# A change to a kernel

A Trainium2 kernel in Tile. Each change is traced through the code before it is run; then its result is given, and at the end why.

## The inputs

From the reference program:

~~~python
D_MODEL = 1024
BATCH = 1
SEQ = 256
DEPTH = 1
EPS = 1e-6
CONV_WIDTH = D_MODEL
CONV_K = 3
GDN_HEADS = 8
GDN_DK = 128
GDN_DV = 128
GDN_CONV_K = 4
GDN_CHUNK = 64
GDN_QK = GDN_HEADS * GDN_DK
GDN_VW = GDN_HEADS * GDN_DV
D_FF = 256 * ((8 * D_MODEL // 3 + 255) // 256)
FFN_CONV_K = 3
IN_SPLITS = (CONV_WIDTH, CONV_WIDTH, CONV_WIDTH, GDN_QK, GDN_QK, GDN_VW, GDN_VW, GDN_HEADS, GDN_HEADS, D_MODEL, D_MODEL)
IN_WIDTH = sum(IN_SPLITS)
ATT_GROUPS = ((128, 1), (512, 4), (2048, 16))
ATT_HEADS_PER_GROUP = 4
ATT_HEADS = ATT_HEADS_PER_GROUP * len(ATT_GROUPS)
ATT_HEAD_DIM = 128
ATT_BLOCK = 128
ATT_W = ATT_HEADS * ATT_HEAD_DIM
ATT_OUT_W = ATT_HEADS_PER_GROUP * ATT_HEAD_DIM
RET_HEADS = 4
RET_QK_DIM = D_MODEL // RET_HEADS
RET_V_DIM = 2 * D_MODEL // RET_HEADS
RET_QK_W = RET_HEADS * RET_QK_DIM
RET_V_W = RET_HEADS * RET_V_DIM
RET_CHUNK = 128
D_FF_2 = 4 * D_MODEL
IN_W = sum(IN_SPLITS_2)
_drawn_inputs = setup_inputs
def setup_inputs(seed=0):
    out = dict(first_inputs(seed))
    for name, value in second_inputs(seed + 1).items():
        if name != "x":
            out[name + "_2"] = value
    return out
def setup_inputs(seed=0):
    import zlib
    import numpy as np
    out = dict(_drawn_inputs(seed))
    spreads = {}
    factors = {'gdn_norm_g': 7.382,
     'norm_ffn_g': 3.359,
     'norm1_g_2': 3.732,
     'q_norm_g_2': 8.0,
     'k_norm_g_2': 8.0,
     'ret_gn_g_2': 21.916,
     'ret_gn_b_2': 21.526,
     'norm2_g_2': 11.662}
    for name, (base, spread) in spreads.items():
        noise = np.random.default_rng([zlib.crc32(name.encode()), seed]).standard_normal(out[name].shape)
        drawn = base * np.exp(spread * noise) if base else spread * noise
        out[name] = jnp.asarray(drawn.astype(out[name].dtype))
    for name, factor in factors.items():
        out[name] = (out[name] * factor).astype(out[name].dtype)
    return out
~~~

## The kernel

This version passes the check below. Parts that the changes do not touch are left out, as marked.

~~~python
import numpy as np
import concourse.bass as bass
import concourse.tile as tile
from concourse import mybir
F32 = mybir.dt.float32
F32R = mybir.dt.float32r
I32 = mybir.dt.int32
AF = mybir.ActivationFunctionType
ALU = mybir.AluOpType
PSUM = bass.MemoryType.PSUM
MUL, ADD, SUB = ALU.mult, ALU.add, ALU.subtract
EPS = 1e-6
T = 256
D = 1024
RAW_BUFS = 3
N_BUCKETS = 14
HL_BUFS = 3
# ... lines 18 to 26 stand in the diff
        self.halves, self.cols, self.delay, self.start = halves, cols, delay, start
def constants():
    p = np.arange(128)
    ident = np.eye(128, dtype=np.float32)
    tri = (p[:, None] <= p[None, :]).astype(np.float32)
    neg = np.where(p[None, :] >= p[:, None], 0.0, NEG).astype(np.float32)
    lev = []
    for b in (32, 64):
        bi, bj = p[:, None] // b, p[None, :] // b
        lev.append(((bi % 2 == 1) & (bj == bi - 1)).astype(np.float32))
    cst = np.concatenate([ident, tri, neg] + lev + [np.ones((128, 128), np.float32)], axis=1)
# ... lines 38 to 58 left out
def build(tc, A):
    nc = tc.nc
    ACT, DVE, POOL, PE, SP = nc.scalar, nc.vector, nc.gpsimd, nc.tensor, nc.sync
    from contextlib import ExitStack
    ctx = ExitStack()
    with ctx:
        raw_p = ctx.enter_context(tc.tile_pool(name="raw", bufs=RAW_BUFS))
        hl_p = ctx.enter_context(tc.tile_pool(name="hl", bufs=HL_BUFS))
        c_p = ctx.enter_context(tc.tile_pool(name="cst", bufs=1))
        b_p = ctx.enter_context(tc.tile_pool(name="buck", bufs=1))
        t_p = ctx.enter_context(tc.tile_pool(name="tmp", bufs=2))
        m_p = ctx.enter_context(tc.tile_pool(name="mid", bufs=2))
        s_p = ctx.enter_context(tc.tile_pool(name="scr", bufs=1, space=bass.MemoryType.DRAM))
        d_p = ctx.enter_context(tc.tile_pool(name="psd", bufs=4, space=PSUM))
        x_p = ctx.enter_context(tc.tile_pool(name="psx", bufs=4, space=PSUM))
        ctx.enter_context(tc.manual_schedule())
        _build(tc, nc, A, ACT, DVE, POOL, PE, SP, raw_p, hl_p, c_p, b_p, t_p, m_p, s_p, d_p, x_p)
def _build(tc, nc, A, ACT, DVE, POOL, PE, SP, raw_p, hl_p, c_p, b_p, t_p, m_p, s_p, d_p, x_p):
# ... lines 77 to 89 left out
    def free(*ts):
        for t in ts:
            free_tags.insert(0, tag_of.pop(id(t))[0])
    def tmp(tag, shape=(2, 256), dt=F32, bufs=None):
        return t_p.tile([128] + list(shape), dt, tag=tag, name=nm(tag), **({"bufs": bufs} if bufs else {}))
    def cst(name, shape, dt=F32):
        return c_p.tile(list(shape), dt, tag=name, name=name)
    def psx(shape=(512,)):
        t = x_p.tile([128, 512], F32, tag="x", name=nm("x"))
        return shaped(t, shape)
# ... lines 100 to 108 left out
    def act(out, in_, func, **kw):
        ACT.activation(out=out, in_=in_, func=func, **kw)
    def tt(eng, out, a, b, op):
        eng.tensor_tensor(out=out, in0=a, in1=b, op=op)
    def stt(out, in0, scalar, in1, op0, op1):
        DVE.scalar_tensor_tensor(out=out, in0=in0, scalar=scalar, in1=in1, op0=op0, op1=op1)
    def ts(out, in0, s1, op0, s2=None, op1=None):
        if s2 is None:
            DVE.tensor_scalar(out=out, in0=in0, scalar1=s1, scalar2=None, op0=op0)
        else:
            DVE.tensor_scalar(out=out, in0=in0, scalar1=s1, scalar2=s2, op0=op0, op1=op1)
    def f(ap):
        return ap.bitcast(F32)
# ... lines 122 to 129 left out
    def rsqrt(y, v, n, steps=3, dve=False):
        a = tmp(f"nw{n}", (n,))
        DVE.tensor_scalar(out=y.bitcast(I32), in0=v.bitcast(I32), scalar1=-0.5, scalar2=float(0x5F3759DF), op0=MUL, op1=ADD)
        for _ in range(steps):
            if dve:
                tt(DVE, a, y, y, MUL)
                stt(a, a, -0.5, v, MUL, MUL)
                stt(y, a, 1.5, y, ADD, MUL)
                continue
            tt(POOL, a, y, y, MUL)
# ... lines 140 to 151 stand in the diff
    ones = cm[:, 5, :]
    prm = cst("prm", [128, 3, 128])
    gg = cst("ggc", [128, 8])
# ... lines 155 to 175 left out
        (SP, ACT)[i].dma_start(out=x_tm[:, i, :], in_=xr_d[:, i, :])
    SP.dma_start(out=cm[:, 0, :], in_=A["c_mats"][:, 0:128])
# ... lines 178 to 192 left out
    POOL.dma_start(out=pr_rows[44:56, 2, :], in_=A["q_norm_g_2"].rearrange("o f q -> (o f) q"))
    POOL.dma_start(out=pr_rows[56:68, 2, :], in_=A["k_norm_g_2"].rearrange("o f q -> (o f) q"))
# ... lines 195 to 197 left out
    POOL.dma_start(out=adt[:, 0, :], in_=A["gdn_A_log"].rearrange("o h -> (o h)").partition_broadcast(128))
    POOL.dma_start(out=adt[:, 1, :], in_=A["gdn_dt_bias"].rearrange("o h -> (o h)").partition_broadcast(128))
    X = alloc([8, 256], what="X")
    Hh = alloc([8, 256], F32R, "Hh")
    Hl = alloc([8, 256], F32R, "Hl")
    S = {"x": (Hh, Hl)}
    def param_cols(t, n):
        ps = psd((128,))
        PE.transpose(ps[:, 0:n], pr_rows[0:n, t, :], ident[0:n, 0:n])
        act(prm[:, t, 0:n], ps[:, 0:n], AF.Copy)
    def startup():
# ... lines 209 to 213 left out
        ts(ss, ss, 1.0 / D, MUL, EPS, ADD)
        act(r, ss, AF.Sqrt)
        DVE.reciprocal(out=r, in_=r)
        tt(DVE, a, r, r, MUL)
        stt(a, a, -0.5, ss, MUL, MUL)
        stt(r, a, 1.5, r, ADD, MUL)
        for h in range(2):
            hs = slice(512 * h, 512 * h + 512)
            ts(junk[:, 0, hs], x_tm[:, 0, hs], r[:, 0:1], MUL)
            act(junk[:, 1, hs], x_tm[:, 1, hs], AF.Copy, scale=r[:, 1:2])
# ... lines 224 to 231 stand in the diff
                ft = 2 * ft2 + j
                for i in range(2):
                    PE.transpose(ps[:, j, 128 * i:128 * i + 128], junk[:, i, 128 * ft:128 * ft + 128], ident)
            for j in range(2):
                ft = 2 * ft2 + j
                act(Hh[:, ft, :], ps[:, j, :], AF.Copy, scale=g_mix(ft))
# ... lines 238 to 245 stand in the diff
        yield
        param_cols(1, 121)
        param_cols(2, 100)
        tt(POOL, gg, prm[:, 1, 96:104], prm[:, 1, 104:112], MUL)
        for ft2 in range(4):
            yield
            ps = psx((2, 256))
            for j in range(2):
                for i in range(2):
# ... lines 255 to 261 stand in the diff
    def w3(raw, kt, n):
        return raw[:, 0:kt * n].rearrange("p (k n) -> p k n", n=n)
    def load_w(name, k0, kt, c0, n):
        def go(raw):
            src = A[name][k0 * 128:(k0 + kt) * 128, c0:c0 + n] if len(A[name].shape) == 2 else A[name][0, k0 * 128:(k0 + kt) * 128, c0:c0 + n]
            SP.dma_start(out=w3(raw, kt, n), in_=src.rearrange("(k p) n -> p k n", p=128))
        return go
    def three(out, w, wl, xh, xl, first, last):
        PE.matmul(out, lhsT=w, rhs=xh, start=first, stop=False, skip_group_check=True)
        PE.matmul(out, lhsT=w, rhs=xl, start=False, stop=False, skip_group_check=True)
        PE.matmul(out, lhsT=wl, rhs=xh, start=False, stop=last, skip_group_check=True)
    def three_t(out, xh, xl, w, wl, first, last):
        PE.matmul(out, lhsT=xh, rhs=w, start=first, stop=False, skip_group_check=True)
        PE.matmul(out, lhsT=xh, rhs=wl, start=False, stop=False, skip_group_check=True)
        PE.matmul(out, lhsT=xl, rhs=w, start=False, stop=last, skip_group_check=True)
# ... lines 277 to 297 left out
        for half in range(2):
# ... lines 299 to 315 left out
    KQ = [alloc([2, 8, 128], what="KQ") for _ in range(2)]
    V = alloc([8, 256], what="V")
# ... lines 318 to 342 left out
    gd = {}
    def ab_mm(H, L, half):
        ps = psd((256,))
# ... lines 346 to 355 left out
    def gates():
        ps = psx((2, 16))
# ... lines 358 to 361 left out
        bet, xx, na, u, m, s, s2, p, g = (sm(n) for n in ("bet", "sx", "sna", "su", "smx", "ss_", "ss2", "spp", "gg"))
# ... lines 363 to 372 left out
        DVE.reciprocal(out=s, in_=s)
# ... lines 374 to 377 left out
        pts(fl(p), fl(s2), 1.0 / 17, MUL, 1.0 / 15, ADD)
        for k in range(6, -1, -1):
            tt(POOL, fl(p), fl(p), fl(s2), MUL)
            pts(fl(p), fl(p), 1.0 / (2 * k + 1), ADD)
        pts(fl(s), fl(s), -2.0, MUL)
        tt(POOL, fl(p), fl(p), fl(s), MUL)
        tt(POOL, fl(p), fl(p), fl(m), SUB)
        for c in range(2):
            tt(POOL, g[:, c, :], p[:, c, :], nA[:, 0, :], MUL)
        yield
# ... lines 388 to 420 stand in the diff
    def q_ok():
        gd["q_ok"] = True
        return
# ... lines 424 to 430 stand in the diff
        ks = alloc([2, 8, 128], what="ks")
        gd["ks"] = ks
        gd["sums"] = cst("gsum", [128, 2, 2, 8])
        for c in range(2):
            for half in range(2):
                ps = psx((4, 128))
                for i in range(4):
                    PE.transpose(ps[:, i, :], K[c][:, 4 * half + i, :], ident)
                yield
                for i in range(4):
                    h = 4 * half + i
                    jk = tmp("jk", (128,))
# ... lines 443 to 466 stand in the diff
            p1 = psx((4, 128))
            for i in range(4):
                u = 4 * q + i
                c, h = u // 8, u % 8
                PE.matmul(p1[:, i, :], lhsT=K[c][:, h, :], rhs=K[c][:, h, :], start=i == 0, stop=i == 3, skip_group_check=True)
            yield
            sl = slice(4 * q, 4 * q + 4)
            tt(DVE, U[:, sl, :], p1, gam[:, sl, :], MUL)
            tt(POOL, U[:, sl, :], U[:, sl, :], bk2[:, sl].unsqueeze(2).to_broadcast([128, 4, 128]), MUL)
# ... lines 476 to 484 stand in the diff
            (POOL, ACT)[b % 2].dma_start(out=d1[b].rearrange("u r c -> r u c"), in_=U[bs, :, bs])
        ebd = alloc([2, 32, 32], what="ebd")
        blk, eb = ebd[0:64, 0], ebd[0:64, 1]
        POOL.dma_start(out=blk, in_=d1.rearrange("b u r c -> (b u) r c"))
        def subst():
# ... lines 490 to 492 left out
            for _ in range(3):
                yield
            def step(eng, i):
                w = 32 - i
                t = tmp("bt", (256,))[0:64, 0:i * w].rearrange("p (r c) -> p r c", c=w)
                tt(eng, t, blk[:, 0:i, i:i + 1].to_broadcast([64, i, w]), eb[:, i:i + 1, i:32].to_broadcast([64, i, w]), MUL)
                tt(eng, eb[:, 0:i, i:32], eb[:, 0:i, i:32], t, SUB)
# ... lines 500 to 505 left out
            POOL.memset(gd["Em"], 0.0)
# ... lines 507 to 509 left out
            for _ in range(3):
                yield
            for dd, dst in ((d3, gd["Dm"]), (d2, gd["Em"])):
# ... lines 513 to 515 left out
            free(ebd)
            for _ in range(2):
                yield
            gd["sub_ok"] = True
# ... lines 520 to 527 stand in the diff
                for i in range(4):
                    PE.transpose(ps[:, i, :], Q[c][:, 4 * half + i, :], ident)
                yield
                for i in range(4):
                    h = 4 * half + i
                    jk = tmp("jk", (128,))
                    act(jk, ps[:, i, :], AF.Square, accum_out=sums[:, 1, c, h:h + 1])
        AT = alloc([16, 128], what="AT")
        for q in range(4):
            p2 = psx((4, 128))
            for i in range(4):
                u = 4 * q + i
                c, h = u // 8, u % 8
                PE.matmul(p2[:, i, :], lhsT=K[c][:, h, :], rhs=Q[c][:, h, :], start=i == 0, stop=i == 3, skip_group_check=True)
            yield
# ... lines 543 to 554 stand in the diff
            hops += [[(1, q)] for q in range(4)] if lv < 1 else [[(1, 0), (1, 1)], [(1, 2), (1, 3)]]
            for hop in hops:
                got = []
                for st, q in hop:
                    sl = slice(4 * q, 4 * q + 4)
                    ps, pd = psx((4, 128)), None
                    for i in range(4):
                        u = 4 * q + i
                        if st == 0:
                            PE.matmul(ps[:, i, :], lhsT=U[:, u, :], rhs=Dm[:, u, :], start=i == 0, stop=i == 3, skip_group_check=True)
                        else:
                            PE.matmul(ps[:, i, :], lhsT=P[:, u, :], rhs=Em[:, u, :], start=i == 0, stop=i == 3, skip_group_check=True)
                    if st == 1 and lv < 1:
                        pd = psx((4, 128))
                        for i in range(4):
                            u = 4 * q + i
                            PE.matmul(pd[:, i, :], lhsT=Em[:, u, :], rhs=P[:, u, :], start=i == 0, stop=i == 3, skip_group_check=True)
                    got.append((st, sl, ps, pd))
                yield
                for st, sl, ps, pd in got:
                    if st == 0:
                        tt(DVE, P[:, sl, :], ps, lev_m[lv].unsqueeze(1).to_broadcast([128, 4, 128]), MUL)
                    else:
# ... lines 578 to 584 stand in the diff
            yield
        for q in range(4):
            c, half = q // 2, q % 2
            ps = psx((4, 128))
            for i in range(4):
                PE.transpose(ps[:, i, :], ch(V, 4 * half + i, c), ident)
            yield
            for i in range(4):
                u = 4 * q + i
                act(vh[:, u, :], ps[:, i, :], AF.Copy, scale=srk[:, u:u + 1])
        free(V)
        y = alloc([2, 8, 128], what="y")
        o = alloc([16, 128], what="o")
        so = cst("so", [128, 2, 8])
        neg_e = cst("neg_e", [128, 8])
        POOL.tensor_scalar(out=neg_e, in0=gd["eg"][:, 1, :], scalar1=-1.0, scalar2=None, op0=MUL)
        for c in range(2):
# ... lines 602 to 626 left out
            for half in range(2):
                po = psx((4, 128))
# ... lines 629 to 631 left out
                if c == 0:
                    pS = psx((4, 128))
                    for i in range(4):
                        h = 4 * half + i
                        PE.matmul(pS[:, i, :], lhsT=kt0[:, h, :], rhs=y[:, 1, h, :], start=i == 0, stop=i == 3, skip_group_check=True)
                yield
                dst = o[:, 8 * c + 4 * half:8 * c + 4 * half + 4, :]
                if c == 0:
                    DVE.tensor_copy(out=St[:, 4 * half:4 * half + 4, :], in_=pS)
                    act(dst, po, AF.Copy)
                else:
                    tt(DVE, dst, po, qs[:, 4 * half:4 * half + 4, :], ADD)
                for i in range(4):
                    h = 4 * half + i
# ... lines 646 to 652 stand in the diff
        rsqrt(rq, sq, 16)
        POOL.tensor_scalar(out=rqs, in0=rq, scalar1=128 ** -0.5, scalar2=None, op0=MUL)
        yield
        tt(POOL, sof, sof, rqs, MUL)
        tt(POOL, sof, sof, rqs, MUL)
        POOL.tensor_scalar(out=sof, in0=sof, scalar1=1.0 / 128, scalar2=EPS, op0=MUL, op1=ADD)
        yield
        rsqrt(fo, sof, 16)
        tt(POOL, fo, fo, rqs, MUL)
        for h2 in range(4):
# ... lines 663 to 668 stand in the diff
        while "z_ok" not in S:
            yield
        zs = S["zs"]
        for h2 in range(4):
            ps = psx((2, 256))
# ... lines 674 to 677 left out
            t = tmp("w", bufs=W_BUFS)
            sl = slice(2 * h2, 2 * h2 + 2)
            stt(t, ps, g_gdn, zs[:, sl, :], MUL, MUL)
            split_act(Oh[:, sl, :], Ol[:, sl, :], t)
        free(o, zs)
        S["ob"] = (Oh, Ol)
# ... lines 684 to 769 left out
    def yb_evac(p):
        def go(box):
            if p == 0:
                S["mix"] = (alloc([8, 256], F32R, "mxh"), alloc([8, 256], F32R, "mxl"))
            sl = slice(2 * p, 2 * p + 2)
            u = tmp("w", bufs=W_BUFS)
            tt(DVE, u, box[0], S["gb"][:, sl, :], MUL)
# ... lines 777 to 785 stand in the diff
    for p in range(4):
        fm_job("w_b_out", 256 * p, "ob", yb_evac(p))
    nrm = {}
    def sum_cols(tiles):
        n = len(tiles)
        ps = psx((n, 2))
        for a, acc in enumerate(tiles):
            for i in range(2):
                PE.matmul(ps[:, a, i:i + 1], lhsT=acc[:, 128 * i:128 * i + 128], rhs=ones[:, 0:1],
                          start=a + i == 0, stop=a + i == n, skip_group_check=True)
        return ps.rearrange("p a b -> p (a b)")
    def bcast_rows(cols):
        ps = psx((2, 128))
        for i in range(2):
            PE.matmul(ps[:, i, :], lhsT=cols[:, i:i + 1].to_broadcast([128, 128]), rhs=ident, start=i == 0, stop=i == 1,
                      skip_group_check=True)
        return ps.rearrange("p a b -> p (a b)")
    def res_evac(p, key, gcol, out_key):
        def go(box):
# ... lines 805 to 824 left out
            else:
                sq = tmp("w", bufs=W_BUFS)
                act(sq, x[:, sl, :], AF.Square)
                if p < 3:
                    tt(POOL, nrm["acc"], nrm["acc"], sq, ADD)
                    if p == 2:
                        tt(POOL, nrm["acc"][:, 0, :], nrm["acc"][:, 0, :], nrm["acc"][:, 1, :], ADD)
                else:
                    tt(DVE, sq[:, 0, :], sq[:, 0, :], sq[:, 1, :], ADD)
                    tt(DVE, sq[:, 0, :], sq[:, 0, :], nrm["acc"][:, 0, :], ADD)
                    nrm["last"] = sq[:, 0, :]
            if p == 3:
                free(*S[key])
# ... lines 838 to 844 stand in the diff
        v = tmp("sv", (2,))
        ts(v, ps, 1.0 / D, MUL, EPS, ADD)
        r = tmp("sr", (2,))
        rsqrt(r, v, 2, dve=True)
        yield
        ps = bcast_rows(r)
        yield "early"
        S["rb"] = cst("rb", [128, 1, 256])
        act(S["rb"], ps.unsqueeze(1), AF.Copy)
# ... lines 854 to 856 left out
    def up_evac(m, gate):
        def go(box):
# ... lines 859 to 868 left out
            if gate:
                sg = tmp("w", bufs=W_BUFS)
                act(sg, acc, AF.Sigmoid)
                gs = tmp("keep")
# ... lines 873 to 895 left out
    def x2_evac():
# ... lines 897 to 939 left out
            yield
        nrm["sq"] = [q[0][:, 0, :] for q in sqs]
# ... lines 942 to 947 stand in the diff
        ts(v[:, 0:2], ps[:, 0:2], 1.0 / D, MUL, EPS, ADD)
        ts(v[:, 2:4], v[:, 0:2], EPS, MUL)
        stt(v[:, 2:4], ps[:, 2:4], 1.0 / D, v[:, 2:4], MUL, ADD)
        r = cst("r12", [128, 4])
        rsqrt(r, v, 4, dve=True)
# ... lines 953 to 955 left out
        ps = bcast_rows(r[:, 0:2])
        yield
        rb1 = cst("rb1", [128, 256])
        act(rb1, ps, AF.Copy)
        ps = bcast_rows(r[:, 2:4])
        yield
        S["rb"] = cst("rb", [128, 1, 256])
        act(S["rb"], ps.unsqueeze(1), AF.Copy)
# ... lines 964 to 970 stand in the diff
        if 0 < m < 9:
            down_job(m - 1)
    for m in (8, 9, 10):
        down_job(m)
    at, rt = {}, {}
    def qk_evac(w, g):
        def go(box):
            if w == 0 and g == 0:
                at["q01"], at["qk2"] = alloc([2, 2, 512], what="q01"), alloc([2, 2, 512], what="qk2")
                at["bias"] = [alloc([8, 256], what="bi"), alloc([8, 256], what="bi")]
                SP.dma_start(out=at["bias"][0], in_=A["c_bias"][:, 0:8, :])
                SP.dma_start(out=at["bias"][1][:, 0:4, :], in_=A["c_bias"][:, 8:12, :])
                SP.dma_start(out=at["bias"][1][:, 4:8, :], in_=A["c_dec"])
                rt["dec"] = at["bias"][1][:, 4:8, :]
# ... lines 985 to 1009 left out
    def att_t():
        ssf = at["ss"].rearrange("p a b c -> p (a b c)")
        rs = cst("ars", [128, 2, 2, 12])
# ... lines 1013 to 1023 left out
        for _ in range(AT_Y):
# ... lines 1025 to 1046 left out
    def att_main():
        while "att_T" not in S:
            yield
        rs = at["rs"]
        st = {}
        def scores(o, i):
            if i == 0:
                ps = [psx((3, 128))]
            else:
                ps = [psx((2, 256)), psx((1, 256))]
            for g in range(3):
                qT, kT = at["T", 0, g][:, o, :], at["T", 1, g][:, o, :]
                if i == 0:
                    PE.matmul(ps[0][:, g, :], lhsT=qT[:, 0:128], rhs=kT[:, 0:128], start=g == 0, stop=g == 2, skip_group_check=True)
                else:
                    PE.matmul(ps[g // 2][:, g % 2, :], lhsT=qT[:, 128:256], rhs=kT, start=g != 1, stop=g != 0, skip_group_check=True)
            st["ps", o, i] = ps
        def soft1(o, i):
            if i == 0:
                st["s", o] = (shaped(tmp("w", (512,), bufs=W_BUFS), (3, 128)), alloc([2, 6, 128], what="s"))
                st["mx", o], st["den", o] = tmp("mx", (2,)), tmp("den", (2,))
            s, mx, den = st["s", o], st["mx", o], st["den", o]
            ps = st.pop(("ps", o, i))
            s0, s1 = s[0], s[1][:, 0].rearrange("p (g t) b -> p g (t b)", t=2)
            for g in range(3):
                h = 4 * g + o
                b = at["bias"][0][:, h, :] if h < 8 else at["bias"][1][:, h - 8, :]
                if i == 0:
# ... lines 1075 to 1080 stand in the diff
        def soft2(o, i):
            s, den = st["s", o], st["den", o]
            part = (s[1][:, 0] if i else s[0]).rearrange("p a b -> p (a b)")
            DVE.reciprocal(out=den[:, i:i + 1], in_=den[:, i:i + 1])
            ts(part, part, den[:, i:i + 1], MUL)
        def trans(o, i):
            s = st["s", o]
            ps = [psx((4, 128)) for _ in range(1 + i)]
            for n in range(6 if i else 3):
                PE.transpose(ps[n // 4][:, n % 4, :], s[1][:, 0, n, :] if i else s[0][:, n, :], ident)
            st["tp", o, i] = ps
        def trans_ev(o, i):
            ps = st.pop(("tp", o, i))
            if i == 0:
                st["pt", o] = (shaped(tmp("w", (512,), bufs=W_BUFS), (3, 128)), st["s", o][1][:, 1])
                act(st["pt", o][0], ps[0][:, 0:3, :], AF.Copy)
            else:
                act(st["pt", o][1][:, 0:4, :], ps[0], AF.Copy)
                DVE.tensor_copy(out=st["pt", o][1][:, 4:6, :], in_=ps[1][:, 0:2, :])
        def values(o):
            po = psx((256,))
            pt = st["pt", o]
            for g in range(3):
                v = at[2, g]
                hs = slice(128 * o, 128 * o + 128)
                PE.matmul(po[:, 0:128], lhsT=v[:, 0, hs], rhs=pt[0][:, g, :], start=g == 0, stop=False, skip_group_check=True)
# ... lines 1107 to 1136 stand in the diff
        for h2 in range(2):
            sl = slice(2 * h2, 2 * h2 + 2)
            split_act(oa[0][:, sl, :], oa[1][:, sl, :], at["oa"][:, sl, :])
# ... lines 1140 to 1146 stand in the diff
                    start=(att_t,) if w == 1 and g == 2 else ())
    for g in range(3):
        tm_jobs("w_in_2", 3072 + 512 * g, "x2", v_evac(g), start=(att_main,) if g == 2 else ())
    def rqk_evac(key, p):
        def go(box):
            if p == 0:
                rt[key] = alloc([8, 256], what=key)
            tt(DVE, rt[key][:, 2 * p:2 * p + 2, :], box[0], S["rb"].to_broadcast([128, 2, 256]), MUL)
# ... lines 1155 to 1167 left out
    def ret_main():
        mv = cst("rmv", [128, 8, 2])
        rs_ = {}
        def scores(h):
            ps = psx((3, 128))
            q, k = rt["qr"], rt["kr"]
            for kk in range(2):
                ft = 2 * h + kk
                PE.matmul(ps[:, 0:2, :].rearrange("p a b -> p (a b)"), lhsT=k[:, ft, 0:128], rhs=q[:, ft, :], start=kk == 0, stop=False, skip_group_check=True)
            for kk in range(2):
                ft = 2 * h + kk
                PE.matmul(ps[:, 2, :], lhsT=k[:, ft, 128:256], rhs=q[:, ft, 128:256], start=False, stop=kk == 1, skip_group_check=True)
            rs_["s", h] = ps
        def scores_ev(h):
            ps = rs_.pop(("s", h))
            st = shaped(tmp("w", (512,), bufs=W_BUFS), (3, 128))
# ... lines 1184 to 1187 left out
        def values(h):
            st = rs_.pop(("t", h))
            v = rt["vr", h // 2][:, h % 2]
            po = [psx(), psx()]
            PE.matmul(po[0], lhsT=st[:, 0, :], rhs=v[:, 0, :], start=True, stop=True)
            PE.matmul(po[1], lhsT=st[:, 1, :], rhs=v[:, 0, :], start=True, stop=False)
            PE.matmul(po[1], lhsT=st[:, 2, :], rhs=v[:, 1, :], start=False, stop=True)
            rs_["o", h] = po
        def values_ev(h):
            po = rs_.pop(("o", h))
            if h % 2 == 0:
                rt["o", h // 2] = alloc([2, 2, 512], what="ro")
            for i in range(2):
                o = rt["o", h // 2][:, h % 2, i, :]
                act(o, po[i], AF.Copy)
# ... lines 1203 to 1208 stand in the diff
                yield
                scores_ev(h)
            if h > 0:
                values(h - 1)
                yield
                values_ev(h - 1)
        free(rt["qr"], rt["kr"], rt["vr", 0], rt["vr", 1], at["bias"][1])
        vv = cst("rvv", [128, 8])
        rs = cst("rrs", [128, 8])
# ... lines 1218 to 1238 stand in the diff
                ps = psx((2, 256))
                pss.append(ps)
                for j in range(2):
                    for i in range(2):
                        PE.transpose(ch(ps, j, i), rt["o", h // 2][:, h % 2, i, 128 * (2 * j2 + j):128 * (2 * j2 + j) + 128], ident)
            yield
            ts_ = []
            for j2 in range(2):
                ft0 = 4 * h + 2 * j2
                t = tmp("w", bufs=W_BUFS)
                ts_.append(t)
                for j in range(2):
                    act(t[:, j, :], pss[j2][:, j, :], AF.Identity, scale=gn_g(ft0 + j), bias=gn_b(ft0 + j))
# ... lines 1252 to 1267 stand in the diff
        def go(box):
            if p == 0:
                S["gr"] = []
            if p % 4 == 0:
                S["gr"].append(alloc([8, 256], what="gr"))
            u = tmp("w", bufs=W_BUFS)
            tt(DVE, u, box[0], S["rb"].to_broadcast([128, 2, 256]), MUL)
            yield
            sg = tmp("w", bufs=W_BUFS)
            act(sg, u, AF.Sigmoid)
            sl = slice(2 * (p % 4), 2 * (p % 4) + 2)
            tt(POOL, S["gr"][p // 4][:, sl, :], u, sg, MUL)
# ... lines 1280 to 1309 left out
    def pb_evac(p):
        def go(box):
# ... lines 1312 to 1314 left out
            u = tmp("w", bufs=W_BUFS)
            tt(DVE, u, box[0], S["sb"][:, sl, :], MUL)
            tt(DVE, u, u, S["sa"][:, sl, :], ADD)
            yield
            split_act(S["y"][0][:, sl, :], S["y"][1][:, sl, :], u)
            if p == 3:
                free(S["sa"], S["sb"], *S["or0"], *S["or1"])
        return go
    for p in range(4):
        box = []
# ... lines 1325 to 1331 stand in the diff
        r2 = cst("r2", [128, 2])
        ts(r2, ps, 1.0 / D, MUL, EPS, ADD)
        DVE.reciprocal(out=r2, in_=r2)
# ... lines 1335 to 1337 left out
        for p in range(4):
            ps = psd((2, 256))
            for i in range(2):
                for j in range(2):
                    PE.transpose(ps[:, i, 128 * j:128 * j + 128], X[:, 2 * p + j, 128 * i:128 * i + 128], ident)
# ... lines 1343 to 1381 left out
        while key not in S:
# ... lines 1383 to 1385 left out
    stalls, cur, early = [], [0], {}
# ... lines 1387 to 1393 left out
    def do_split(n):
        if n >= N:
            return
        j, h = units[n]
        H = hl_p.tile([128, 1024], F32R, tag="H", name=nm("H"))
        L = hl_p.tile([128, 1024], F32R, tag="L", name=nm("L"))
        c = jobs[j].cols
        split_act(H[:, 0:c], L[:, 0:c], raws[j][:, h * c:h * c + c])
        hls[n] = (H, L)
        if h == jobs[j].halves - 1:
            raws.pop(j)
            do_load(j + RAW_BUFS)
# ... lines 1406 to 1424 left out
    for n in range(N + 4):
        cur[0] = n
        if 1 <= n <= N:
            j, h = units[n - 1]
            if h == jobs[j].halves - 1 and jobs[j].evac:
                pend.append((n + jobs[j].delay, jobs[j]))
        for it in list(pend):
            if it[0] <= n:
                pend.remove(it)
                evs.append((it[1].evac(), it[1].start))
        adv(auxes, True)
        adv(evs)
        do_split(n + HL_BUFS - 1)
# ... lines 1438 to 1450 stand in the diff
       "w_up_2", "w_down_2"]
def kernel(**inputs):
    import concourse.bacc as bacc
    from concourse.bass_utils import run_bass_kernel_spmd
    nc = bacc.Bacc("TRN2", target_bir_lowering=False, num_devices=1)
    arrays, A = {}, {}
    given = {n: np.ascontiguousarray(inputs[n]) for n in INS}
    given.update(constants())
    for n, a in given.items():
        arrays[f"in_{n}_dram"] = a
        A[n] = nc.dram_tensor(f"in_{n}_dram", a.shape, mybir.dt.from_np(a.dtype), kind="ExternalInput").ap()
    A["out"] = nc.dram_tensor("out_0_dram", (1, T, D), F32, kind="ExternalOutput").ap()
    with tile.TileContext(nc) as tc:
        build(tc, A)
    r = run_bass_kernel_spmd(nc, [arrays], core_ids=[0])
    return r.results[0]["out_0_dram"]
~~~

## The check

Each version is built for the chip and then run in the instruction-level simulator with its race detector on. The run must end, and the outputs must be finite and agree with the reference within bounds. A version can fail by a data race, a semaphore race, a deadlock, NaN or inf, wrong values, a read of memory that it has not written, or a refusal by the build. The simulator fills memory that was never written with NaN and refuses most reads of bytes that still belong to an earlier tile. Tile gives a tile its slot at its first write; tiles of one tag take their slots in the order in which the code first writes them, while other ready work may be reordered; a deadlock over slots is found when the kernel is built. The race detector takes semaphore waits and drains, with what follows from them, as order. Queue order serves between TensorE's matmuls and transposes, except in the row-tile case below; on another engine it does not order a compute instruction's write after an earlier compute instruction's read, whatever the distance. It also counts as data races, when nothing orders them, two engines on one PSUM bank and 32-partition quadrant, reads included; two matmuls from different row tiles of one tiling mode into one bank and quadrant; and two Pool instructions in which different Q7 cores both read or both write the same 16 partitions, the cores being counted from each operand's start partition. A wait on an engine's compute instruction covers its earlier compute instructions. Most reads of SBUF or PSUM bytes last written under another tensor's name are refused, padding included.

## Change 1, to the kernel above

~~~diff
--- before.py
+++ after.py
@@ -18,9 +18,11 @@
 W_BUFS = 7
 N_WARM = 6
 NEG = -1.0e30
-SUB_W = 12
+SUB_W = 11
 DG, DV, DQ = 1, 0, 3
 AT_Y = 4
+SQ_Y = 1
+GAM_Y = 2
 class Job:
     def __init__(self, load, mm, evac, halves=2, cols=1024, delay=0, start=()):
         self.load, self.mm, self.evac = load, mm, evac
@@ -140,12 +142,6 @@
             tt(POOL, a, a, v, MUL)
             pts(a, a, -0.5, MUL, 1.5, ADD)
             tt(POOL, y, y, a, MUL)
-    def dump(name, ap):
-        if name in ("unit", "aux"):
-            if "log" in A:
-                A["log"](nc, name, ap)
-        elif "d_" + name in A:
-            SP.dma_start(out=A["d_" + name], in_=ap)
     cm = cst("cmats", [128, 6, 128])
     ident, tri, negm = cm[:, 0, :], cm[:, 1, :], cm[:, 2, :]
     lev_m = [cm[:, 3 + i, :] for i in range(2)]
@@ -224,8 +220,8 @@
         wps = psd()
         for i in range(N_WARM):
             PE.matmul(wps, lhsT=warm[:, 0:128], rhs=warm, start=True, stop=True, skip_group_check=True)
+        do_split(0)
         param_cols(0, 128)
-        do_split(0)
         for ft2 in range(4):
             ps = psx((2, 256))
             for j in range(2):
@@ -238,8 +234,6 @@
             for j in range(2):
                 ft = 2 * ft2 + j
                 stt(Hl[:, ft, :], ps[:, j, :], g_mix(ft), f(Hh[:, ft, :]), MUL, SUB)
-        dump("Hh", f(Hh))
-        dump("Hl", f(Hl))
         free(junk, warm)
     def startup_rest():
         yield
@@ -255,7 +249,6 @@
                     PE.transpose(ps[:, j, 128 * i:128 * i + 128], x_tm[:, i, 128 * (2 * ft2 + j):128 * (2 * ft2 + j) + 128], ident)
             yield
             act(X[:, 2 * ft2:2 * ft2 + 2, :], ps, AF.Copy)
-        dump("X", X)
         free(x_tm, pr_rows)
     jobs = []
     auxes = []
@@ -388,33 +381,52 @@
         yield
         yield from gdn_decay()
         yield from gdn_main()
+    def gdn_norm_k():
+        sums = gd["sums"]
+        rr = cst("grr", [128, 2, 16])
+        sk, sq = (sums[:, w].rearrange("p b c -> p (b c)") for w in range(2))
+        rk, rq = rr[:, 0, :], rr[:, 1, :]
+        srk = cst("srk", [128, 16])
+        bk2 = cst("bk2", [128, 16])
+        rqs = cst("rqs", [128, 16])
+        betf = gd["bet"].rearrange("p c h -> p (c h)")
+        ts(sk, sk, EPS, ADD)
+        rsqrt(rk, sk, 16)
+        tt(POOL, srk, sk, rk, MUL)
+        tt(POOL, bk2, rk, rk, MUL)
+        tt(POOL, bk2, bk2, betf, MUL)
+        gd.update(srk=srk, bk2=bk2, rqs=rqs, rq=rq, sq=sq)
     def gdn_decay():
         g = gd["g"]
         yield
         ps = psx((2, 8))
         for c in range(2):
             PE.matmul(ps[:, c, :], lhsT=tri, rhs=g[:, c, :], start=c == 0, stop=c == 1, skip_group_check=True)
+        pr = psx((128,))[0:16, :]
+        PE.matmul(pr, lhsT=g.rearrange("p a b -> p (a b)"), rhs=tri, start=True, stop=True)
         yield
         ng = cst("ng", [128, 16])
         eg = cst("eg", [128, 2, 8])
         gd["eg"] = eg
         ts(ng, ps.rearrange("p a b -> p (a b)"), -1.0, MUL)
         act(eg.rearrange("p a b -> p (a b)"), ng, AF.Exp, scale=-1.0)
+        grow = tmp("gr", (128,), bufs=1)[0:16, :]
+        DVE.tensor_copy(out=grow, in_=pr)
         gam = alloc([16, 128], what="gam")
-        for q in range(4):
-            ps = psx((4, 128))
-            for i in range(4):
-                u = 4 * q + i
-                PE.matmul(ps[:, i, :], lhsT=g[:, u // 8, u % 8:u % 8 + 1].to_broadcast([128, 128]), rhs=tri,
-                          start=i == 0, stop=i == 3, skip_group_check=True)
-            yield
-            for i in range(4):
-                u = 4 * q + i
-                stt(gam[:, u, :], ps[:, i, :], ng[:, u:u + 1], negm, ADD, ADD)
-            if q > 0:
-                act(gam[:, 4 * q - 4:4 * q, :], gam[:, 4 * q - 4:4 * q, :], AF.Exp)
-        yield
-        act(gam[:, 12:16, :], gam[:, 12:16, :], AF.Exp)
+        gs = s_p.tile([16, 128], F32, tag="gs", name="gs")
+        SP.dma_start(out=gs, in_=grow)
+        SP.dma_start(out=gam.rearrange("p a b -> p (a b)"), in_=gs.rearrange("a b -> (a b)").partition_broadcast(128))
+        while "k_ok" not in gd:
+            yield
+        gdn_norm_k()
+        for _ in range(GAM_Y):
+            yield
+        for q in range(2):
+            for u in range(8 * q, 8 * q + 8):
+                stt(gam[:, u, :], gam[:, u, :], ng[:, u:u + 1], negm, ADD, ADD)
+            yield
+            for r in range(2):
+                act(gam[:, 8 * q + 4 * r:8 * q + 4 * r + 4, :], gam[:, 8 * q + 4 * r:8 * q + 4 * r + 4, :], AF.Exp)
         gd["gam"] = gam
     def ch(t, h, c):
         return t[:, h, 128 * c:128 * c + 128]
@@ -424,7 +436,6 @@
         yield
     def v_ok():
         gd["v_ok"] = True
-        dump("V", V)
         return
         yield
     def gdn_keys():
@@ -443,24 +454,14 @@
                     act(jk, ps[:, i, :], AF.Square, accum_out=gd["sums"][:, 0, c, h:h + 1])
                 if c == 0:
                     DVE.tensor_copy(out=ks[:, 0, 4 * half:4 * half + 4, :], in_=ps)
+                if (c, half) == (1, 1):
+                    gd["k_ok"] = True
                 yield
     def gdn_main():
         ks, sums = gd["ks"], gd["sums"]
         kt0, St = ks[:, 0], ks[:, 1]
-        rr = cst("grr", [128, 2, 16])
-        sk, sq = (sums[:, w].rearrange("p b c -> p (b c)") for w in range(2))
-        rk, rq = rr[:, 0, :], rr[:, 1, :]
-        srk = cst("srk", [128, 16])
-        bk2 = cst("bk2", [128, 16])
-        rqs = cst("rqs", [128, 16])
-        dump("g", gd["g"])
-        dump("bet", gd["bet"])
-        betf = gd["bet"].rearrange("p c h -> p (c h)")
-        ts(sk, sk, EPS, ADD)
-        rsqrt(rk, sk, 16)
-        tt(POOL, srk, sk, rk, MUL)
-        tt(POOL, bk2, rk, rk, MUL)
-        tt(POOL, bk2, bk2, betf, MUL)
+        rq, sq = gd["rq"], gd["sq"]
+        srk, bk2, rqs = (gd[k] for k in ("srk", "bk2", "rqs"))
         U = alloc([16, 128], what="U")
         gam = gd["gam"]
         for q in range(4):
@@ -476,9 +477,6 @@
         dec0 = cst("dec0", [128, 8])
         DVE.tensor_copy(out=dec0.unsqueeze(2), in_=gam[:, 0:8, 127:128])
         tt(DVE, dec0, dec0, bk2[:, 0:8], MUL)
-        dump("U", U)
-        dump("bk2", bk2)
-        dump("srk", srk)
         d1, d2, d3 = (s_p.tile([4, 16, 32, 32], F32, tag=f"scr{i}", name=f"scr{i}") for i in range(3))
         for b in range(4):
             bs = slice(32 * b, 32 * b + 32)
@@ -520,8 +518,6 @@
         auxes.append((subst(), ()))
         while "q_ok" not in gd:
             yield
-        dump("KQ0", KQ[0])
-        dump("KQ1", KQ[1])
         for c in range(2):
             for half in range(2):
                 ps = psx((4, 128))
@@ -543,12 +539,9 @@
             sl = slice(4 * q, 4 * q + 4)
             tt(DVE, AT[:, sl, :], p2, gam[:, sl, :], MUL)
         free(gam, KQ[0])
-        dump("AT", AT)
         while "sub_ok" not in gd:
             yield
         Em, Dm = gd["Em"], gd["Dm"]
-        dump("Em0", Em)
-        dump("Dm0", Dm)
         P = alloc([16, 128], what="P")
         for lv in range(2):
             hops = [[(0, 0), (0, 1)], [(0, 2), (0, 3)]]
@@ -578,7 +571,6 @@
                         tt(DVE, Em[:, sl, :], Em[:, sl, :], ps, SUB)
                         if pd is not None:
                             tt(DVE, Dm[:, sl, :], Dm[:, sl, :], pd, SUB)
-        dump("Em", Em)
         free(P, Dm, U)
         vh = alloc([16, 128], what="vh")
         while "v_ok" not in gd:
@@ -646,7 +638,6 @@
                     jk = tmp("jk", (128,))
                     act(jk, o[:, 8 * c + h, :], AF.Square, accum_out=so[:, c, h:h + 1])
         free(y, qs, vh, AT, Em, ks, KQ[1])
-        dump("o", o)
         sof = so.rearrange("p c h -> p (c h)")
         fo = cst("fo", [128, 16])
         ts(sq, sq, EPS, ADD)
@@ -663,6 +654,7 @@
             for c in range(2):
                 sl = slice(8 * c + 2 * h2, 8 * c + 2 * h2 + 2)
                 tt(POOL, o[:, sl, :], o[:, sl, :], fo[:, sl].unsqueeze(2).to_broadcast([128, 2, 128]), MUL)
+        yield
         yield
         yield
         Oh, Ol = alloc([8, 256], F32R, "Oh"), alloc([8, 256], F32R, "Ol")
@@ -777,9 +769,6 @@
             tt(DVE, u, u, S["Y"][:, sl, :], ADD)
             yield
             split_act(S["mix"][0][:, sl, :], S["mix"][1][:, sl, :], u)
-            if p == 0:
-                dump("Y", S["Y"])
-                dump("obh", f(S["ob"][0]))
             if p == 3:
                 free(S["gb"], S["Y"], *S["ob"])
         return go
@@ -838,7 +827,6 @@
         return go
     S["X"] = X
     def norm_rows():
-        dump("x1", X)
         yield
         ps = sum_cols([nrm["last"]])
         yield "early"
@@ -942,6 +930,8 @@
     def norm_two():
         while "sq" not in nrm:
             yield
+        for _ in range(SQ_Y):
+            yield
         ps = sum_cols(nrm["sq"])
         yield "early"
         v = tmp("sw", (4,))
@@ -964,7 +954,6 @@
         for ft in range(8):
             stt(X[:, ft, :], X[:, ft, :], g_fin(ft), rb1, MUL, MUL)
             yield
-        dump("xr", X)
     for m in range(11):
         for gate in (True, False):
             fm_job("w_up", (0 if gate else 2816) + 256 * m, "xf", up_evac(m, gate), delay=(DG if gate else DV) if m == 0 else 0)
@@ -1075,6 +1064,8 @@
                     stt(s0[:, g, :], ps[0][:, g, :], rs[:, 0, 0, h:h + 1], b[:, 128:256], MUL, ADD)
                 else:
                     stt(s1[:, g, :], ps[g // 2][:, g % 2, :], rs[:, 0, 1, h:h + 1], b, MUL, ADD)
+        def soft_exp(o, i):
+            s, mx, den = st["s", o], st["mx", o], st["den", o]
             part = (s[1][:, 0] if i else s[0]).rearrange("p a b -> p (a b)")
             DVE.tensor_reduce(out=mx[:, i:i + 1], in_=part, axis=mybir.AxisListType.X, op=ALU.max, negate=True)
             act(part, part, AF.Exp, bias=mx[:, i:i + 1], accum_out=den[:, i:i + 1])
@@ -1107,30 +1098,36 @@
                 PE.matmul(po[:, 128:256], lhsT=v[:, 0, hs], rhs=pt[1][:, 2 * g, :], start=False, stop=False, skip_group_check=True)
                 PE.matmul(po[:, 128:256], lhsT=v[:, 1, hs], rhs=pt[1][:, 2 * g + 1, :], start=False, stop=g == 2, skip_group_check=True)
             st["po", o] = po
-        for o in range(5):
-            if o < 4:
-                scores(o, 0)
-                yield
-                soft1(o, 0)
-                scores(o, 1)
-                yield
-                soft2(o, 0)
-                soft1(o, 1)
-            if o > 0:
-                trans(o - 1, 0)
-                yield
-            if o < 4:
-                soft2(o, 1)
-            if o > 0:
-                trans_ev(o - 1, 0)
-                trans(o - 1, 1)
-                yield
-                trans_ev(o - 1, 1)
-                values(o - 1)
-            yield
-            if o > 0:
-                free(st["s", o - 1][1])
-                act(at["oa"][:, o - 1, :], st.pop(("po", o - 1)), AF.Copy)
+        def head(o):
+            scores(o, 0)
+            yield
+            soft1(o, 0)
+            soft_exp(o, 0)
+            scores(o, 1)
+            yield
+            soft2(o, 0)
+            soft1(o, 1)
+            yield
+            soft_exp(o, 1)
+            trans(o, 0)
+            if o < 3:
+                auxes.append((head(o + 1), ()))
+            yield
+            soft2(o, 1)
+            trans_ev(o, 0)
+            yield
+            trans(o, 1)
+            yield
+            trans_ev(o, 1)
+            yield
+            values(o)
+            yield
+            free(st["s", o][1])
+            act(at["oa"][:, o, :], st.pop(("po", o)), AF.Copy)
+            st["done", o] = True
+        auxes.append((head(0), ()))
+        while ("done", 3) not in st:
+            yield
         free(*at["T01"], at["T2"], at["bias"][0], at["v01"])
         oab = alloc([2, 4, 256], F32R, "oab")
         oa = (oab[:, 0], oab[:, 1])
@@ -1140,7 +1137,6 @@
         free(at["v2oa"])
         S["oa"] = oa
         at["oab"] = oab
-        dump("oa", f(oa[0]))
     for w in range(2):
         for g in range(3):
             tm_jobs("w_in_2", 1536 * w + 512 * g, "x2", qk_evac(w, g), delay=DQ if w == 0 and g == 0 else 0,
@@ -1203,6 +1199,11 @@
                 bs = tmp("bs", (6,))
                 DVE.bn_stats(out=bs, in_=po[i])
                 DVE.bn_aggr(out=mv[:, 2 * h + i, :], in_=bs)
+        def normed(h):
+            for i in range(2):
+                n = 2 * h + i
+                o = rt["o", h // 2][:, h % 2, i, :]
+                ts(o, o, mv[:, n, 0:1], SUB, rs[:, n:n + 1], MUL)
         for h in range(5):
             if h < 4:
                 scores(h)
@@ -1218,21 +1219,17 @@
         ts(vv.unsqueeze(2), mv[:, :, 1:2], EPS, ADD)
         rsqrt(rs, vv, 8)
         yield
+        normed(0)
+        normed(1)
         while "gr_ok" not in S:
             yield
         orr = [(alloc([8, 256], F32R, "orh"), alloc([8, 256], F32R, "orl")) for _ in range(2)]
-        def normed(h):
-            for i in range(2):
-                n = 2 * h + i
-                o = rt["o", h // 2][:, h % 2, i, :]
-                ts(o, o, mv[:, n, 0:1], SUB, rs[:, n:n + 1], MUL)
         def out_split(h):
             for j2, t in enumerate(rs_.pop(("g", h))):
                 ft0 = 4 * h + 2 * j2
                 oh, ol = orr[ft0 // 8]
                 sl = slice(ft0 % 8, ft0 % 8 + 2)
                 split_act(oh[:, sl, :], ol[:, sl, :], t)
-        normed(0)
         for h in range(4):
             pss = []
             for j2 in range(2):
@@ -1252,16 +1249,14 @@
                 gr = S["gr"][ft0 // 8][:, ft0 % 8:ft0 % 8 + 2, :]
                 tt(POOL, t, t, gr, MUL)
             rs_["g", h] = ts_
-            if h < 3:
-                normed(h + 1)
+            if h < 2:
+                normed(h + 2)
             if h > 0:
                 out_split(h - 1)
         yield
         out_split(3)
         free(rt["o", 0], rt["o", 1], *S["gr"])
         S["or0"], S["or1"] = orr
-        dump("or0", f(orr[0][0]))
-        dump("or1", f(orr[1][0]))
     for h in range(4):
         tm_jobs("w_in_2", 6656 + 512 * h, "x2", vr_evac(h), start=(ret_main,) if h == 3 else ())
     def gr_evac(p):
@@ -1325,7 +1320,6 @@
         fm_job("w_proj_b_2", 256 * p, "or0", None, k0=0, ps_box=box, last=False)
         fm_job("w_proj_b_2", 256 * p, "or1", pb_evac(p), k0=8, ps_box=box)
     def fin_norm():
-        dump("x3", X)
         yield
         ps = sum_cols([nrm["last"]])
         yield
@@ -1438,13 +1432,9 @@
         adv(evs)
         if n < N:
             j, h = units[n]
-            dump("unit", (n, j, h))
             jobs[j].mm(*hls.pop(n), h)
-            dump("aux", (n, j, h))
         adv(auxes)
     assert not evs and not pend and not auxes, (evs, pend, auxes)
-    if stalls:
-        print("STALLS", stalls)
 INS = ["x", "norm_mix_g", "w_in", "conv_a_w", "gdn_conv_w", "gdn_A_log", "gdn_dt_bias", "gdn_norm_g", "w_a_out",
        "w_b_out", "w_o", "norm_ffn_g", "w_up", "ffn_conv_w", "w_down", "norm_final_g", "norm1_g_2", "w_in_2",
        "q_norm_g_2", "k_norm_g_2", "ret_gn_g_2", "ret_gn_b_2", "w_proj_a_2", "w_proj_b_2", "w_out_2", "norm2_g_2",
~~~

### Trace

1. Hunks in order.
- Constants: `SUB_W` 12→11, new `SQ_Y = 1` and `GAM_Y = 2`.
- `dump` and its printed calls go.
- `startup`: `do_split(0)` moves ahead of `param_cols(0, 128)`.
- `gdn_norm_k` takes over the start of `gdn_main` (cst tags grr, srk, bk2, rqs).
- `gdn_decay`: new `pr` (psx bank), `grow` (tmp "gr", one slot), DRAM tile `gs`, two SP DMAs, a wait on `k_ok`, then 16 in-place `stt` and 4 Exp.
- `gdn_keys` sets `k_ok`.
- One more yield before `Oh, Ol`.
- `norm_two`: `SQ_Y` yields.
- Attention: `soft1` is split into `soft1` and `soft_exp`; the loop becomes four `head(o)` generators on `auxes` (psx, "w", "mx", "den", buckets).
- `ret_main`: `normed` is called earlier.

2. Removing `dump`. Each printed call only issues a DMA if the name `"d_" + name` is in `A`, or, for "unit" and "aux", calls `A["log"]` if "log" is in `A`; and `kernel` adds only `INS`, the constants and "out". No such name is visible, so no instruction and no wait disappears. Calls inside omitted lines cannot be seen.

3. `startup`. `do_split(0)` writes H and L from `raws[0]`, whose load is needed in either order. `param_cols` then writes its own psd tile, transposed from `pr_rows`. `g_mix` reads `prm` after both. Neither consumes the other's output, so only engine order changes.

4. `SUB_W`. Its use is in omitted lines. The visible `step` takes i*(32-i) elements, at most 256 at i = 16, which fits tag "bt" whatever the engine or pause count.

5. `gdn_decay`, values. Before: `ps[p,i,j]` = sum over t of g[t,u]·tri[t,j], identical on every partition. Now `pr` has lhsT = g as [128,16] and rhs = `tri`, so row u, column j holds that same sum, with u = 8c+h from "p a b -> p (a b)". `gs` is 16×128 = 2048 floats and the broadcast gives each partition all 2048, landing in `gam[:, u, j]`. `stt` adds `ng[:, u]` and `negm`, as before. For u = 0, 7, 8 and 15 the indices agree: q = 0 covers 0..7, q = 1 covers 8..15. Exp covers 0:4, 4:8, 8:12 and 12:16 once each, after the adds of its half.

6. Are the new operands legal? `pr` is 16 partitions by 128 fp32 columns, 512 B in one bank, with `start=True`. The copy to `grow` is VectorE from PSUM to SBUF with fp32. Both DMAs touch SBUF and DRAM only, on the SP queue. The source repeats through partition step 0, which the Trainium skill allows for a source; the destination names each element once.

7. Is the second DMA ordered after the first? The Trainium skill's DMA page says one queue does not order a DMA's read after an earlier DMA's write; the completion semaphore does. `gs` is a pool tile with both accesses visible, so the tracked read-after-write dependency supplies that wait, as the scratch d1 also needs between `out=d1[b]` and `in_=d1`. All of `gs` is written first. `grow` rows 0..15 are fully written by the copy and nothing reads rows 16..127. `stt` on `gam` likewise waits for the broadcast.

8. Could these SP waits close a cycle with weight loads? The gs DMA waits for the DVE copy, which waits for `pr`, issued a unit earlier on PE. Everything that `pr` needs precedes it in program order. Later weight loads sit behind, which is delay only.

9. psx slots there: `ps` and `pr` are live together for one unit, and `gdn_keys` may hold one more: three of four. Other psx users in that window would be in omitted lines.

10. `k_ok`. It is set when (c, half) is (1,1), after the four Square activations have been issued; the earlier three groups are already issued. `gdn_norm_k` then reads `sums[:, 0]`, all 16 columns written. In the old code `gdn_main` used `gd["ks"]` without waiting, so keys had begun by then; the flag only strengthens this. `gd.update` supplies srk, bk2, rqs, rq and sq before `gdn_main` reads them. `sq` still gets its EPS after the Q squares. If "ob" comes later, `while key not in S` handles a late key.

11. Heads. Phases: 0 scores(0): one bank. 1 soft1(0) releases it, scores(1): two banks. 2 soft1(1) releases both. 3 trans(0): one bank, append next head. 4 trans_ev(0). 5 trans(1): two banks. 6 released. 7 values: one. 8 released.
With the next head starting a unit later: o at 5 holds two, o+1 at phase 1 drops its one and takes two, total four. Before that drop, the count is three. Then o at 6 and o+1 at 2 return to zero; 7 with 3 gives two; 8 with 4, plus o+2 at 0, gives one. Four banks suffice.
If the list is walked live and the next head starts in the same unit, o at 4 and o+1 at 1 give two, then o at 5 reaches four before o+1 at 2 releases two. Later, 7 with 4 and o+2 at 1 gives three, and 8 with 5 gives four at worst, counting o+2's two. It fits as well.

12. Other head tiles. `s[0]` ("w") lives phases 1 to 3 and `pt[0]` 4 to 7; the old `s[0]` lived across about six yields, so "w" pressure falls. "mx" and "den" end by phase 4, before or as the next head reaches phase 1: at most two. Bucket `s` lives 1 to 8: two live with a one-unit start. With a same-unit start, o+2's phase 1 meets o's phase 7, giving three against the old two. Which applies depends on omitted `adv`; the free count there is also unseen. This remains an open risk, not a finding.

13. Data order inside a head: soft2(0) at 2 precedes trans(0) at 3; soft_exp(1) at 3 precedes soft2(1) at 4, then trans(1) at 5. `values` reads `pt` set at 4 and 6. `free` in phase 8 follows `values`. After ("done", 3), the earlier heads are done too, so `at["oa"]` is complete before `split_act`.

14. Overlap with `ret_main`. The old attention took about 21 yields; the new takes 12 + 8 and a poll, about the same, so no new overlap in time with `ret_main` appears.

15. `normed`. Calls are 0 and 1 after `rsqrt(rs, vv, 8)`, then 2 at h = 0 and 3 at h = 1; transposes of head 2 come at h = 2. Each head is normalised exactly once, before its read. `rs` is bound before the first call.

16. `SQ_Y` and the extra yield. The two `sq` tiles live one more unit before `sum_cols`. If they are "w" tiles, they leave five of the seven slots, so five others would have to be live at once before a later one blocks; their rate there is in omitted lines. `S["rb"]` is one unit later, while v and retention jobs follow six q/k jobs.

17. Weighing. The riskiest new access is the broadcast read of `gs`, closed by the tracked dependency on that tile. Residual risk is slot pressure in unseen code: buckets for `s` and psx users beside `pr`. No visible line leads to a failure, so the forecast is that it passes.

Verdict before the run: it passes the check (chance of passing: 81 in 100).

### Result

The version passed the check.

## Why change 1 passed

A near version read memory that it had not written, or went out of bounds:

~~~text
RuntimeError: Attempt to read data for sbuf tensor gsum_632 (id: 80) accessed memory that's partially uninitialized
~~~

From that version to this one (the hunks that bear on the fault; 18 others are left out):

~~~diff
--- before.py
+++ after.py
@@ -428,4 +417,6 @@
         SP.dma_start(out=gs, in_=grow)
         SP.dma_start(out=gam.rearrange("p a b -> p (a b)"), in_=gs.rearrange("a b -> (a b)").partition_broadcast(128))
+        while "k_ok" not in gd:
+            yield
         gdn_norm_k()
         for _ in range(GAM_Y):
@@ -465,4 +455,6 @@
                 if c == 0:
                     DVE.tensor_copy(out=ks[:, 0, 4 * half:4 * half + 4, :], in_=ps)
+                if (c, half) == (1, 1):
+                    gd["k_ok"] = True
                 yield
     def gdn_main():
~~~

The easiest place to break was `gdn_norm_k()`. Previously its work stood at the start of `gdn_main`, after the seven yields of the old `gdn_decay`. Now it is called inside `gdn_decay`, with two unconditional yields before it, while `gdn_keys` writes `sums[:, 0]` in four groups; the last group of four `act(..., accum_out=...)` calls comes after seven of that generator's yields.

The call begins with `ts(sk, sk, EPS, ADD)`, which reads all 16 key columns. `while "k_ok" not in gd: yield` holds it until `gdn_keys` has issued the (1, 1) group and set `gd["k_ok"] = True`. Only then do all 16 writes precede the read in program order, so that Tile's tracked dependency can make the read wait.

The near version lacks both the wait and the flag. Its message, `gsum_632 ... partially uninitialized`, names the `gsum` tile and fits a read issued before the later groups; the reading instruction is likely that `ts`, since the message names no instruction. The deciding rule, that most reads of bytes not yet written are refused, this one among them, comes from the check and the message; that a dependency covers only accesses traced earlier is how Tile works. The 18 other hunks between the two versions are left out, so they cannot be checked here.

On a chip. No chip run of this version is shown, and a pass in the simulator leaves that open.

The trace in hindsight. The forecast was right. Step 10 decided the real risk: it follows `k_ok` to the last Square group and finds all 16 columns written.

Its remark "the flag only strengthens this" is false. The read moved from behind seven yields to behind two, and the near version without the flag failed, so the flag is necessary.

Step 17 names the `gs` broadcast as the riskiest access; the near run points to `gsum`. The counts in steps 11, 12 and 15 recompute as stated.

The result settles the open doubts for this simulated run: bucket and "w" slots, the psx users beside `pr`, and `SQ_Y`. Steps 4, 9, 12 and 16 rested on left-out lines.

To carry over. When a read of accumulated columns is moved earlier among interleaved generators, count the yields before it against those before the last write, and look for a flag set only after that last write is issued.
